# A change to a kernel

A Trainium2 kernel in raw Bass. Each change is traced through the code before it is run; then its result is given, and at the end why.

## The inputs

From the reference program:

~~~python
D_MODEL = 1024
BATCH = 1
SEQ = 2048
DEPTH = 2
DEC_BATCH = 8
DEC_SEQ = 1
PAST_LEN = 4096
PAGE_SIZE = 128
HEAD_DIM = 64
GROUP_W = D_MODEL // 4
CONV_W = GROUP_W
CONV_K = 3
RWKV_W = GROUP_W
RWKV_HEADS = RWKV_W // HEAD_DIM
LORA_W = 64
LORA_A = 64
RWKV_SHIFT_W = 3 * RWKV_W + LORA_W + LORA_A
MLA_HEADS = GROUP_W // HEAD_DIM
Q_RANK = 256
KV_RANK = 128
NOPE_DIM = 64
ROPE_DIM = 32
V_DIM = HEAD_DIM
MLA_W = MLA_HEADS * V_DIM
N_MEM = 256
MEM_HEADS = 4
MEM_W = MEM_HEADS * HEAD_DIM
D_MIX = CONV_W + RWKV_W + MLA_W + MEM_W
IN_SPLITS = (CONV_W, CONV_W, CONV_W, CONV_W, RWKV_SHIFT_W, RWKV_W, Q_RANK, KV_RANK, ROPE_DIM, MLA_W, MEM_W, MEM_W)
D_IN = 4 * CONV_W + RWKV_SHIFT_W + RWKV_W + Q_RANK + KV_RANK + ROPE_DIM + MLA_W + 2 * MEM_W
RWKV_SPLITS = (RWKV_W, RWKV_W, RWKV_W, LORA_W, LORA_A)
Q_BLOCK = 128
RMS_EPS = 1e-6
LNX_EPS = 64e-5
ROPE_BASE = 10000.0
DECAY_SCALE = 0.6065306597
MLA_SCALE = (NOPE_DIM + ROPE_DIM) ** -0.5
NEG_INF = -1e30
~~~

The reference program's inputs, by name, type and shape:

~~~text
x_prompt: float32 [1, 2048, 1024]
x_sample: float32 [8, 1, 1024]
cache_ckv: float32 [2, 320, 128, 128]
cache_krope: float32 [2, 320, 128, 32]
cache_mem_k: float32 [2, 8, 256, 4, 64]
cache_mem_v: float32 [2, 8, 256, 4, 64]
state_conv: float32 [2, 8, 2, 256]
state_rwkv_shift: float32 [2, 8, 896]
state_rwkv: float32 [2, 8, 4, 64, 64]
page_table: int32 [8, 32]
mem_prompt: float32 [1, 256, 1024]
pre_norm_g: float32 [2, 1024]
post_norm_g: float32 [2, 1024]
w_in: float32 [2, 1024, 3360]
w_out: float32 [2, 1024, 1024]
conv_w: float32 [2, 3, 256]
rwkv_mu: float32 [2, 896]
rwkv_w0: float32 [2, 256]
rwkv_w2: float32 [2, 64, 256]
rwkv_a0: float32 [2, 256]
rwkv_a2: float32 [2, 64, 256]
rwkv_k_k: float32 [2, 256]
rwkv_k_a: float32 [2, 256]
rwkv_r_k: float32 [2, 4, 64]
rwkv_lnx_g: float32 [2, 256]
rwkv_lnx_b: float32 [2, 256]
mla_q_norm_g: float32 [2, 256]
mla_w_uq: float32 [2, 256, 384]
mla_kv_norm_g: float32 [2, 128]
mla_w_uk: float32 [2, 128, 4, 64]
mla_w_uv: float32 [2, 128, 4, 64]
mem_norm_g: float32 [2, 1024]
w_mem_k: float32 [2, 1024, 256]
w_mem_v: float32 [2, 1024, 256]
~~~

## The kernel

This version passes the check below. Parts that the changes do not touch are left out, as marked.

~~~python
from contextlib import ExitStack
import concourse.bass as bass
import numpy as np
from concourse import mybir
F32 = mybir.dt.float32
BF16 = mybir.dt.bfloat16
I32 = mybir.dt.int32
ALU = mybir.AluOpType
ACT = mybir.ActivationFunctionType
AX = mybir.AxisListType.X
MULT, ADD, SUB, POW, MAX, MIN = ALU.mult, ALU.add, ALU.subtract, ALU.pow, ALU.max, ALU.min
P = 128
D = 1024
KD = D // P
L = 2
S = 2048
# ... lines 17 to 34 left out
GROUPS = [("wlal", 1792, 128), ("k", 1280, 256), ("r", 1024, 256), ("v", 1536, 256), ("ckv", 2432, 192),
          ("qd", 2176, 256), ("mq", 2848, 256), ("cx", 512, 256), ("cc", 256, 256), ("cb", 0, 256),
          ("cg", 768, 256), ("rg", 1920, 256), ("ag", 2592, 256), ("mg", 3104, 256)]
NG = len(GROUPS)
TILES = [(g, i, 128 * i, min(128, w - 128 * i)) for g, (_, _, w) in enumerate(GROUPS) for i in range((w + 127) // 128)]
NTILES = len(TILES)
BY_ACT = {"wlal", "k", "r", "v", "ckv", "qd", "mq", "cx"}
ACT_TILES = [t for t, x in enumerate(TILES) if GROUPS[x[0]][0] in BY_ACT]
LAST = [max(t for t, x in enumerate(TILES) if x[0] == g) for g in range(NG)]
DVE_TILES = [t for t, x in enumerate(TILES) if GROUPS[x[0]][0] not in BY_ACT]
OUT_ORDER = [0, 1, 4, 5, 6, 7, 2, 3]
PAIRS = [t for t, x in enumerate(TILES) if t < 17 and x[1] == 0 and GROUPS[x[0]][2] == 256]
NPAIR = len(PAIRS)
# ... lines 48 to 66 left out
def loads_of_slot(g):
    return 16 * sum(2 if GROUPS[q][1] == 0 else 1 for q in range(g % 2, g + 1, 2))
# ... lines 69 to 96 left out
class Block:
    def __init__(self, l, block, m=None, e=None):
        self.m, self.e = m, e
        self.l, self.block, self.prompt = l, block, block is not None
        self.px = l * IT + block + 1 if self.prompt else l * IT
        self.ot = l * IT + (block if self.prompt else NB)
        if self.prompt:
            self.it, self.ip, self.tok, self.n, self.tiles = l * NB + block, l * NB + block, block * T, T, 2
        else:
            self.n, self.tiles = NS, 1
        self.ns = NS if block == 0 else 0
        self.unit = l * NS + block - 1 if block else None
        self.steps = 0
        self.turns = self.prompt and block + 1 < NB
        self.last = self.prompt and block + 1 == NB
        self.bank = 0 if self.last else 4
        self.fast = bool(block)
        self.fp = l * (NB - 1) + block - 1 if self.fast else None
class Sig:
    def __init__(self, ctx, nc, name, n, base=0):
        self.h, self.n, self.base = ctx.enter_context(nc.semaphore(name)), n, base
    def at(self, it, k):
        return it * self.n + (k + self.base)
def build_program(nc, a):
    ctx = ExitStack()
    with ctx:
# ... lines 123 to 132 left out
        win = sb("win", [P, 2, KD, 256])
        wout = sb("wout", [P, 2, D])
        wsum = sb("wsum", [P, 2, 3, KD // 2, P])
# ... lines 136 to 224 left out
        winf = win[:, :, :, :].rearrange("p s k n -> p (s k n)")
# ... lines 226 to 294 left out
        s_wi = [sig(f"w_in_loaded{i}", loads_of_slot(NG - 2 + i)) for i in range(2)]
        s_pj = sig("projected", NTILES, base=1)
        s_pa = sig("projection_read", NTILES)
        s_px = sig("pair_first_bank_done", NPAIR)
        s_p1 = sig("pair_first_product_copied", NPAIR)
        s_pp = sig("pair_read", NPAIR)
        s_ws = sig("weight_sums_ready", 4 * NPAIR)
# ... lines 302 to 411 left out
        blk = ctx.enter_context(nc.Block())
        def prompt_loop(eng, body, l):
            for m in range(NB // 2):
                for e in range(2):
                    body(Block(l, m * 2 + e, m, e), m, e)
# ... lines 417 to 435 left out
        def _(sp):
# ... lines 437 to 441 left out
            def memory_loads(l):
                sl = bass.ds(l, 1)
                sp.wait_ge(s_pj.h, s_pj.at(l * NB, 0))
# ... lines 445 to 469 left out
            for l in range(L):
# ... lines 471 to 502 left out
                def block(B):
                    rope_rows(B)
                    for g in range(2 if B.block else 0, NG):
# ... lines 506 to 510 left out
                        if g == 6 and B.turns:
# ... lines 512 to 528 left out
                def in_weights(ip, g):
                    _, c0, w = GROUPS[g]
                    if g < 2:
                        sp.wait_ge(s_pj.h, s_pj.at(ip - 1, LAST[NG - 2 + g] + 1) if ip % NB else s_pj.at(ip, 0))
                    else:
                        sp.wait_ge(s_pj.h, s_pj.at(ip, LAST[g - 2] + 1))
                    w = 160 if GROUPS[g][0] == "ckv" else w
                    src = a["w_in"][sl, :, c0:c0 + w].rearrange("a (k p) n -> p (a k) n", p=P)
                    for k0, k1 in ([(0, KD)] if c0 else [(1, KD), (0, 1)]):
                        sp.dma_start(win[:, g % 2, k0:k1, 0:w], src[:, k0:k1, :]).then_inc(s_wi[g % 2].h, 16)
                def out_weights(it, ip, i):
# ... lines 540 to 542 left out
                    elif i < 4 and last:
                        sp.wait_ge(s_pj.h, s_pj.at(ip, 25))
# ... lines 545 to 552 left out
                def prompt_block(B, m, e):
# ... lines 554 to 562 left out
                    if B.turns:
# ... lines 564 to 569 left out
                    memory_rows(B.unit + 1 if B.block else l * NS, B.it)
# ... lines 571 to 595 left out
                B = Block(l, None)
# ... lines 597 to 614 left out
        def _(pe):
# ... lines 616 to 638 left out
            def tile(B, t, k0=0, k1=KD):
                g, i, c, f = TILES[t]
                bank = tile_bank(t)
                if k0 == 0:
                    if i == 0:
                        pe.wait_ge(s_wi[g % 2].h, s_wi[g % 2].at(B.ip, loads_of_slot(g)))
                    if f == 64:
                        pe.wait_ge(s_kc.h, s_kc.at(B.ip, 1))
                    if B.fast and t in (7, 8):
                        pe.wait_ge(s_pp.h, s_pp.at(B.fp, 2))
                    elif B.fast and t in (17, 18):
                        pe.wait_ge(s_pp.h, s_pp.at(B.fp, NPAIR))
# ... lines 651 to 662 left out
                if f == 64:
                    for k in range(KD):
                        for j in range(2):
                            n = P + j * B.ns
                            last = mm(PP[bank][64 * j:64 * j + 64, 0:n], win[:, g % 2, k, c:c + 64], hT[:, k, j * P:j * P + n], k == 0, k == KD - 1)
                    last.then_inc(s_pj.h, 1)
                    return
                for k in range(k0, k1):
                    last = mm(PP[bank][0:f, 0:T + B.ns], win[:, g % 2, k, c:c + f], hT[:, k, 0:T + B.ns], k == 0, k == KD - 1)
                if k1 == KD:
                    last.then_inc(s_pj.h, 1)
            def pair(B, i):
                t = PAIRS[i]
                g = TILES[t][0]
                w, x, s = win[:, g % 2], hT, wsum[:, (B.fp * NPAIR + i) % 2]
# ... lines 678 to 683 left out
                A = [[w[:, a * halfK:(a + 1) * halfK, f * P:(f + 1) * P] for a in range(2)] for f in range(2)]
                H = [[x[:, a * halfK:(a + 1) * halfK, j * P:(j + 1) * P] for j in range(2)] for a in range(2)]
                pe.wait_ge(s_wi[g % 2].h, s_wi[g % 2].at(B.ip, loads_of_slot(g)))
                if i == 1:
                    pe.wait_ge(s_pa.h, s_pa.at(B.ip, 1))
                elif i in (2, 3, 5):
                    pe.wait_ge(s_pp.h, s_pp.at(B.fp, {2: 1, 3: 3, 5: 4}[i]))
# ... lines 691 to 694 left out
                n = B.fp * NPAIR + i
                product(X, 0, A[0][0], H[0][0])
                product(X, 1, A[0][1], H[1][0])
                if i == 0:
                    pe.wait_ge(s_tc.h, s_tc.at(B.fp, 1))
                pe.wait_ge(s_ws.h, 4 * n + 2)
                product(X, 2, s[:, 0], tsum[:, 1]).then_inc(s_px.h, 1)
                decode(B.unit, t)
                product(Y, 3, A[1][1], tsum[:, 3])
                product(Y, 0, A[1][0], tsum[:, 0])
                pe.wait_ge(s_ws.h, 4 * n + 3)
                product(Y, 1, s[:, 1], tsum[:, 2])
                pe.wait_ge(s_ws.h, 4 * n + 4)
                product(Y, 2, s[:, 2], H[1][1]).then_inc(s_pj.h, 2)
                decode(B.unit, t + 1)
            def project(B):
                if 1 <= B.block <= 5:
                    pe.wait_ge(s_sbk.h, s_sbk.at(B.l, B.block))
                if B.fast:
                    tile(B, 0)
                    decode(B.unit, 0)
# ... lines 716 to 718 left out
                    decode(B.unit, 7)
                    tile(B, 8)
                    lora(B)
                    decode(B.unit, 8)
# ... lines 723 to 794 left out
            def rwkv_chunks(B):
                ip = B.ip
                if B.fast:
                    pe.wait_ge(s_pp.h, s_pp.at(B.fp, 6))
# ... lines 799 to 1033 left out
            def project_out(B):
                w = min(B.n, P)
                if B.turns:
# ... lines 1037 to 1042 left out
                for i0, k in enumerate(OUT_ORDER):
                    if B.turns and i0 == 3:
# ... lines 1045 to 1057 left out
                    if B.last and i0 < 7:
                        decode(B.unit + 1, i0 + 1)
# ... lines 1060 to 1074 left out
            def sample_step(B, i0):
                l = B.l
                if i0 == 1 and B.turns:
# ... lines 1078 to 1223 left out
            for l in range(L):
# ... lines 1225 to 1243 left out
                mm(PP[0][:, 0:NS], shn[:, 0:P], ident[0:NS, 0:NS])
                for i in range(1, 7):
                    tr(PP[0][:, i * NS:(i + 1) * NS], shn[:, i * P:(i + 1) * P], NS)
                for p in range(2):
                    tr(PP[0][:, 64 + 16 * p:80 + 16 * p], cvn[:, p * P:(p + 1) * P], 16)
                for h in range(NH):
                    last = tr(PP[2][0:64, h * P:(h + 1) * P], wukn[:, h * 64:(h + 1) * 64], P)
                last.then_inc(s_wt.h, 1)
                pe.wait_ge(s_wr.h, s_wr.at(l, 1))
                turn_x(l * IT + 1, 1)
                def block(B, m, e):
                    pe.wait_ge(s_hT.h, s_hT.at(B.px, 2))
                    project(B)
                    rwkv_chunks(B)
                    attention(B, l, m, e)
                    attention_out(B)
                    memory(B)
                    project_out(B)
                prompt_loop(lambda: pe, block, l)
                B = Block(l, None)
                unit = l * NS + NS - 1
                decode(unit, 8)
                project_sample(B, 0, (0,))
                decode(unit, 9)
                project_sample(B, 0, (1,))
                project_sample(B, 1, (0, 1))
                decode(unit, 10)
                project_sample(B, 6, (0, 1))
                decode(unit, 11)
                project_sample(B, 7, (0, 1))
                attention_out(B)
                if l + 1 < L:
                    turn_vectors(l + 1)
                pe.wait_ge(s_mix.h, s_mix.at(B.ot, 1))
                for i0 in range(2, 6):
                    project_sample(B, i0, (0, 1))
                if l + 1 < L:
                    turn_memory(l + 1)
        @blk.vector
        def _(v):
            def drain():
                v.drain()
            def scalars(ap, n):
                return ap.unsqueeze(2).broadcast_to([ap.shape[0], ap.shape[1], n])
            def inverse_roots(want, done, last, it, upto, k=1):
                last.then_inc(want.h, k)
                v.wait_ge(done.h, done.at(it, upto))
            def read_vectors(l):
                v.wait_ge(s_vt.h, s_vt.at(l, 1))
                v.tensor_copy(vec[:, :], PP[7][:, 0:NVEC]).then_inc(s_vr.h, 1)
                drain()
            def normalise_memory(l):
                for j in range(2):
                    v.wait_ge(s_mem["ss"].h, s_mem["ss"].at(l, j + 1))
                    last = v.tensor_scalar(st[:, 4 + j:5 + j], st[:, j:j + 1], 1.0 / D, EPS, MULT, ADD)
                    inverse_roots(s_mem["pw"], s_mem["pr"], last, l, j + 1)
                    v.tensor_scalar(memx[:, j, :], memx[:, j, :], st[:, 4 + j:5 + j], None, MULT).then_inc(s_mem["xn"].h, 1)
            def halves(bank, n, parts=P):
                return PP[bank][0:parts, :].rearrange("p (a t) -> p a t", a=2)[:, :, 0:n]
            def take_memory(l):
                v.wait_ge(s_mem["tp"].h, s_mem["tp"].at(l, 2))
                for i in range(4):
                    last = v.tensor_tensor(memT[:, 2 * i:2 * i + 2, :], halves(i, T), scalars(V("mn", 2 * i, 2), T), MULT)
                last.then_inc(s_mem["hT"].h, 1)
            def seen_tiles(B, k):
                v.wait_ge(s_pa.h, s_pa.at(B.ip, k))
            def token_sums(B):
                h = [[hT[:, a * 4:(a + 1) * 4, j * P:(j + 1) * P] for j in range(2)] for a in range(2)]
                v.wait_ge(s_hT.h, s_hT.at(B.px + 1, 2))
                v.wait_ge(s_wou.h, s_wou.at(B.ot, 6))
                v.tensor_tensor(tsum[:, 0], h[0][1], h[0][0], SUB)
                v.tensor_tensor(tsum[:, 2], h[1][1], h[0][1], SUB)
                drain()
# ... lines 1317 to 1337 stand in the diff
                v.wait_ge(s_p1.h, s_p1.at(B.fp, i + 1))
                v.tensor_tensor(dst[:, 0, :].rearrange("p (a t) -> p a t", a=2), X[:, 1:3, :],
                                first[i % 2].unsqueeze(1).broadcast_to([P, 2, P]), ADD)
                drain()
                v.wait_ge(s_pj.h, s_pj.at(B.ip, t + 2))
                v.tensor_tensor(partial, Y[:, 0:2, :], dst[:, 0, P:T].unsqueeze(1).broadcast_to([P, 2, P]), ADD)
                drain()
                v.tensor_tensor(dst[:, 0, P:T], Y[:, 2, :], partial[:, 0, :], ADD)
                v.tensor_tensor(dst[:, 1, 0:P], Y[:, 3, :], partial[:, 1, :], ADD)
                v.tensor_tensor(dst[:, 1, P:T], Y[:, 0, :], partial[:, 1, :], ADD).then_inc(s_pp.h, 1)
                drain()
# ... lines 1349 to 1356 stand in the diff
                cur = pr[:, a0:a1, 1:1 + n]
                d = T3[:, 0:a1 - a0, 0:n]
                v.tensor_copy(halo[:, a0:a1], pr[:, a0:a1, n:n + 1].rearrange("p a o -> p (a o)"))
                v.tensor_tensor(d, pr[:, a0:a1, 0:n], cur, SUB)
                drain()
                v.tensor_tensor(d, d, scalars(V("mu", a0, a1 - a0), n), MULT)
                drain()
                v.tensor_tensor(cur, cur, d, ADD)
                v.tensor_copy(pr[:, a0:a1, 0:1], halo[:, a0:a1].unsqueeze(2)).then_inc(s_shift.h, 1)
                drain()
            def rwkv_prepare(B):
                it, n = B.it, B.n
                kx, rx, vx = (pr[:, i:i + 2, 1:1 + n] for i in (2, 0, 4))
                t1, t2, t3, s_, a_ = (t[:, :, 0:n] for t in (T1, T2, T3, sw, aa))
                shift(B, 6, 7, 1)
                if B.block:
                    decode_operands(B.unit)
                shift(B, 2, 4, 3)
                v.tensor_tensor(t1, kx, scalars(V("kk", 0, 2), n), MULT)
                drain()
                v.tensor_tensor(t2, t1, t1, MULT).then_inc(s_sq.h, 1)
                shift(B, 0, 2, 5)
                if B.block:
                    decode_memory_scores(B.unit)
# ... lines 1381 to 1387 stand in the diff
                v.tensor_scalar(a_, a_, 0.5, 0.5, MULT, ADD)
                drain()
                for p in range(2):
# ... lines 1391 to 1399 stand in the diff
                    seen_tiles(B, 9)
                else:
# ... lines 1402 to 1407 stand in the diff
                v.wait_ge(s_sqd.h, s_sqd.at(it, 1))
                v.tensor_scalar(t2, halves(6, n), 1e-12, None, ADD)
                v.wait_ge(s_sqd.h, s_sqd.at(B.it, 2))
# ... lines 1411 to 1417 stand in the diff
                drain()
                for p in range(2):
                    v.tensor_scalar(T2[:, p, 0:n], aa[:, p, 0:n], -1.0, V("ka", p), ADD, MULT)
                drain()
                v.scalar_tensor_tensor(kx, t2, 1.0, kx, ADD, MULT)
                drain()
# ... lines 1424 to 1431 stand in the diff
                drain()
                v.tensor_tensor(b_, b_, eN[:, :, :], MULT)
                v.tensor_tensor(Kt[:, :, :], kx, eN[:, :, :], MULT)
                tt = lambda t: t.rearrange("p a (j t) -> p a j t", j=2)
                v.tensor_tensor(KR[:, :, :, 0, :], tt(T1[:, :, :]), tt(eK[:, :, :]), MULT)
                v.tensor_tensor(KR[:, :, :, 1, :], tt(rx), tt(eP[:, :, :]), MULT).then_inc(s_rt.h, 1)
                drain()
                if B.fast:
                    take_pair(B, 5, cxs)
                    take_pair(B, 6, u[:, :, 2:2 + T])
            def latents(B):
                n = B.n
                v.scalar_tensor_tensor(ckr[:, 0:n], ckr[:, 0:n], V("kn"), sqn[:, 0, 0:n], MULT, MULT)
                for t in range(2):
                    last = v.scalar_tensor_tensor(qd[:, t, 0:n], qd[:, t, 0:n], V("qn", t), sqn[:, 1, 0:n], MULT, MULT)
                last.then_inc(s_qn.h, 1)
                drain()
            def bonus(B):
                n = B.n
                v.wait_ge(s_sqd.h, s_sqd.at(B.it, 3))
                v.tensor_tensor(bon[:, :, 0:n], halves(3, n), pr[:, 4:6, 1:1 + n], MULT).then_inc(s_bor.h, 1)
            def convolve(n, taps, halves=(0, 1)):
                for p in halves:
                    v.tensor_scalar(T3[:, p, 0:n], taps[p][0], V("conv", p), None, MULT)
                    drain()
                    v.scalar_tensor_tensor(T3[:, p, 0:n], taps[p][1], V("conv", 2 + p), T3[:, p, 0:n], MULT, ADD)
                    drain()
                    v.scalar_tensor_tensor(T3[:, p, 0:n], u[:, p, 2:2 + n], V("conv", 4 + p), T3[:, p, 0:n], MULT, ADD)
            def convolution_input(B):
                if not B.fast:
                    seen_tiles(B, 17)
                v.tensor_tensor(u[:, :, 2:2 + T], u[:, :, 2:2 + T], cxs[:, :, :], MULT).then_inc(s_cv.h, 1)
            def rotary(B, part):
                cos, sin = (cs[NOPE:NOPE + RD, i:i + 1, :].broadcast_to([RD, NH, T]) for i in range(2))
                q, x = qr[NOPE:NOPE + RD, :, :], Q96[NOPE:NOPE + RD, :, :]
                if part == 0:
                    v.wait_ge(s_qpr.h, s_qpr.at(B.it, 2))
                    v.tensor_tensor(x, x, sin, MULT)
                    v.tensor_tensor(q, q, cos, MULT)
                    return
                v.tensor_tensor(x, x, q, ADD)
                v.tensor_scalar(keysT[NOPE:NOPE + RD, :, bass.ds(B.tok, T)], krr[:, :].unsqueeze(1).broadcast_to([RD, NH, T]), 1.0, None, MULT)\
                    .then_inc(s_kvd.h, 1)
            def convolution(B, part):
                if part < 2:
                    convolve(T, [[u[:, p, 0:T], u[:, p, 1:1 + T]] for p in range(2)], (part,))
                    return
                v.tensor_copy(u[:, :, 0:2], u[:, :, T:T + 2])
                seen_tiles(B, 19)
                v.tensor_tensor(mix[:, 0:2, :], mix[:, 0:2, :], T3[:, :, :], MULT)
                v.wait_ge(s_ge.h, s_ge.at(B.ip, 1))
                v.scalar_tensor_tensor(sw[:, :, :], sw[:, :, :], 1.0, aa[:, :, :], ADD, MULT)
                drain()
                v.scalar_tensor_tensor(mix[:, 0:2, :], mix[:, 0:2, :], 0.5, sw[:, :, :], MULT, MULT)
            def gate(B, i, g):
                x = mix[:, 2 + 2 * i:4 + 2 * i, :]
                v.wait_ge(s_ge.h, s_ge.at(B.ip, i + 2))
                v.scalar_tensor_tensor(x, g[:, :, :], 1.0, x, ADD, MULT)
            def rotate_keys(B):
                n = B.n
                v.wait_ge(s_cs.h, s_cs.at(B.it, 32))
                v.tensor_tensor(krp[:, 0:n], krp[:, 0:n], cs[0:RD, 1, 0:n], MULT)
                v.tensor_tensor(krr[:, 0:n], krr[:, 0:n], cs[0:RD, 0, 0:n], MULT)
                drain()
                v.tensor_tensor(krr[:, 0:n], krr[:, 0:n], krp[:, 0:n], ADD).then_inc(s_krr.h, 1)
            def rwkv_chunks(B):
                ip = B.ip
                def level_block(lev, j):
                    if lev:
                        v.wait_ge(s_q.h, s_q.at(ip, (lev - 1) * 2 + j + 1))
                    v.tensor_tensor(Om[j], An[j], mlev[:, lev + 1:lev + 2, :].broadcast_to([P, NH, 64]), MULT).then_inc(s_om.h, 1)
                for j in range(2):
                    v.wait_ge(s_gr.h, s_gr.at(ip, j + 1))
# ... lines 1505 to 1523 left out
                    v.tensor_tensor(xi, K("id64").unsqueeze(1).broadcast_to([P, 2 * NH, 64]), xi, SUB).then_inc(s_grr.h, 1)
# ... lines 1525 to 1528 left out
                for lev in range(5):
# ... lines 1530 to 1536 left out
                    for j in range(2):
                        v.wait_ge(s_xx.h, s_xx.at(ip, lev * 2 + j + 1))
                        d = PP[4 + j][:, :].rearrange("p (h t) -> p h t", t=64)
                        if lev < 4:
                            v.tensor_tensor(XI[j][:, 1, :, :], XI[j][:, 1, :, :], d[:, 4:8, :], SUB)
                        v.tensor_tensor(XI[j][:, 0, 0:2, :], XI[j][:, 0, 0:2, :], d[:, 0:2, :], SUB)
                        d = PP[2 * j][:, T:T + P].rearrange("p (h t) -> p h t", t=64)
                        v.tensor_tensor(XI[j][:, 0, 2:4, :], XI[j][:, 0, 2:4, :], d, SUB).then_inc(s_xxr.h, 1)
# ... lines 1545 to 1706 left out
            def sample_prepare(B):
# ... lines 1708 to 1712 left out
                v.tensor_tensor(sT3, shs[:, :, :], raw[:, :, :], SUB)
# ... lines 1714 to 1768 left out
            def sample_states(l, steps):
# ... lines 1770 to 1772 left out
                for i in steps:
                    spread(l, i)
                    v.wait_ge(s_spe.h, s_spe.at(l, SPE["spread"] + i))
                    for q in range(2):
# ... lines 1777 to 1784 left out
                        elif i == 2:
                            v.tensor_tensor(SW, rows, scalars(part, 64), MULT)
                            drain()
                            v.tensor_tensor(SD[q], SD[q], SW, SUB)
# ... lines 1789 to 1843 left out
            def decode_shift(n):
# ... lines 1845 to 1851 left out
                v.tensor_tensor(sd[:, 32:36], sns[:, b, :], PP[7][:, 400:404], SUB)
                v.tensor_tensor(sd[:, 40:48].rearrange("p (t h) -> p t h", t=2), sd[:, 64:72].rearrange("p (t h) -> p t h", t=2),
                                PP[7][:, 404:408].unsqueeze(1).broadcast_to([P, 2, NH]), SUB).then_inc(s_dm2.h, 1)
            def decode_finish(n):
                b = n % NS
                v.wait_ge(s_dvt.h, s_dvt.at(n, 1))
                v.tensor_tensor(fin[:, 0:4], PP[7][:, 384:388], sd[:, 48:52], ADD)
                v.tensor_tensor(fin[:, 4:8], sd[:, 48:52], sck[:, b:b + 1].broadcast_to([P, NH]), MULT)
                v.tensor_copy(mval[:, b, :, :], PP[7][:, 400:404].rearrange("p (a h) -> p a h", a=2))
                v.tensor_copy(fin[:, 8:16], PP[7][:, 388:396])
                drain()
                v.reciprocal(fin[:, 0:4], fin[:, 0:4])
                v.tensor_tensor(fin[:, 4:8], fin[:, 4:8], PP[7][:, 0:NH], ADD)
                v.tensor_tensor(msum[:, b, :, :].rearrange("p a h -> p (a h)"), fin[:, 8:12], fin[:, 12:16], ADD)
                drain()
                v.tensor_tensor(sOT[:, :, b:b + 1], fin[:, 4:8].unsqueeze(2), fin[:, 0:4].unsqueeze(2), MULT)
                drain()
# ... lines 1869 to 1877 left out
                    last = v.scalar_tensor_tensor(mm_, mm_, 0.5, t4, MULT, MULT)
                drain()
                v.tensor_copy(st[:, 47:48], st[:, 46:47]).then_inc(s_mix.h, 1)
            v.memset(st[:, 40:48], 0.0)
            v.memset(X0[:, :, :], 0.0)
            v.memset(SA[:, :, :], 0.0)
            v.memset(QRz[:, :, :], 0.0)
            v.memset(QLz[:, :], 0.0)
            v.memset(dav4[:, :], 0.0)
            drain()
            v.wait_ge(s_const.h, 32)
            for l in range(L):
                if l == 0:
                    read_vectors(0)
                v.memset(pr[:, :, 0:1], 0.0)
                v.memset(u[:, :, 0:2], 0.0)
                v.memset(BD[:, :, :], 0.0)
                drain()
                if l == 0:
                    normalise_memory(0)
                    take_memory(0)
                v.wait_ge(s_mem["kv"].h, s_mem["kv"].at(l, 2))
                for j in range(2):
                    v.tensor_copy(T1[:, j, :], PP[2 + j][:, 0:256])
                    last = v.tensor_copy(memV[:, j, :], PP[2 + j][:, 256:512])
                last.then_inc(s_mem["kvr"].h, 1)
                v.wait_ge(s_mem["kt"].h, s_mem["kt"].at(l, 1))
                v.tensor_copy(memKT[:, :, :], PP[1][:, :].rearrange("p (a m) -> p a m", a=2))
                v.wait_ge(s_wt.h, s_wt.at(l, 1))
                v.tensor_copy(wuq[:, :, :, 96:112], wuq[:, :, :, 80:96])
                v.tensor_copy(wuq[:, :, :, 112:128], wuq[:, :, :, 64:80])
                v.tensor_copy(wukT[:, :, :], PP[2][0:64, :].rearrange("p (h r) -> p h r", h=NH))
                v.tensor_copy(shs[:, :, :], PP[0][:, 0:56].rearrange("p (a b) -> p a b", a=7))
                v.tensor_copy(cvs[:, :, :, :], PP[0][:, 64:96].rearrange("p (a b k) -> p a b k", a=2, b=NS)).then_inc(s_wr.h, 1)
                v.wait_ge(s_mem["out"].h, s_mem["out"].at(l, 64))
                v.tensor_copy(st[:, 47:48], st[:, 46:47])
                drain()
                def block(B, m, e):
                    rwkv_prepare(B)
                    rwkv_chunks(B)
                    attention(B, l, m, e)
                    memory_max(B, 0)
                    memory_max(B, 1)
                    centre(B)
                    gate(B, 1, Kt)
                    memory_norm(B, 0)
                    gate_attention(B)
                    memory_norm(B, 1)
                    variance(B)
                    gate(B, 2, Bp)
                    drain()
                    memory_out(B)
                    rwkv_finish(B)
                    if B.block == 0:
                        sample_latents(B)
                    elif B.block == 1:
                        sample_prepare(B)
                    elif B.block == 2:
                        sample_states(l, (0, 1, 2))
                    elif B.block == 3:
                        sample_states(l, (3, 4))
                    elif B.block == 4:
                        sample_finish(l)
                    elif B.last:
                        v.wait_ge(s_fp.h, s_fp.at(l, 1))
                        v.tensor_copy(fst[0:7, 0:P], PP[6][0:7, 0:P])
                        v.tensor_copy(fst[0:2, P:3 * P], PP[6][0:2, P:3 * P])
                        v.tensor_copy(fst[0:HD, 3 * P:5 * P], PP[7][0:HD, 0:2 * P]).then_inc(s_fpr.h, 1)
                        decode_operands(B.unit + 1)
                        decode_memory_scores(B.unit + 1)
                        decode_max(B.unit + 1)
                        decode_shift(B.unit + 1)
                    if B.block < 5:
# ... lines 1951 to 1957 stand in the diff
                B, n = Block(l, None), l * NS + NS - 1
                decode_finish(n)
                v.tensor_copy(st[:, 47:48], st[:, 46:47]).then_inc(s_otr.h, 1)
                gate_attention(B)
                drain()
                sample_memory(l)
                if l + 1 < L:
                    read_vectors(l + 1)
                    normalise_memory(l + 1)
                    take_memory(l + 1)
                residual(B)
        @blk.scalar
        def _(act):
            ctx.enter_context(nc.allow_non_contiguous_dma(reason="rows of small states"))
            act.wait_ge(s_const.h, 32)
            for l in range(L):
                sl, sn = bass.ds(l, 1), bass.ds(l + 1, 1)
                def memory_squares(l):
                    act.wait_ge(s_mtl.h, s_mtl.at(l, 16))
                    for j in range(2):
                        act.activation(junk[:, j * D:(j + 1) * D], memx[:, j, :], ACT.Square, accum_out=st[:, j:j + 1]).then_inc(s_mem["ss"].h, 1)
                    act.drain()
                if l == 0:
                    memory_squares(0)
                def memory_out():
                    act.wait_ge(s_mem["kvr"].h, s_mem["kvr"].at(l, 1))
                    for j in range(2):
                        act.dma_start(a["mem_k"][sl, j * P:(j + 1) * P, :].rearrange("a m c -> (a m) c"), T1[:, j, :]).then_inc(s_mem["out"].h, 16)
                        act.dma_start(a["mem_v"][sl, j * P:(j + 1) * P, :].rearrange("a m c -> (a m) c"), memV[:, j, :]).then_inc(s_mem["out"].h, 16)
                def rows_of(px):
                    return xfirst if px == l * IT + 1 else xin
                def sum_squares(px, tiles=2, out=flat3(OO)):
                    if px == l * IT + 1:
                        act.wait_ge(s_xf.h, s_xf.at(l, 16))
                    else:
                        act.wait_ge(s_x.h, s_x.at(px, 16))
                    for j in range(tiles):
                        if j:
                            act.drain()
                        act.activation(out[:, 0:D], rows_of(px)[:, j, :], ACT.Square, accum_out=st[:, j:j + 1]).then_inc(s_ss.h, 2 // tiles)
                    act.drain()
                def normalise(px, j, k=1):
                    if j:
                        act.wait_ge(s_xt.h, s_xt.at(px, j))
                    act.wait_ge(s_xr.h, s_xr.at(px, j + k))
                    act.mul(xn[:, :], rows_of(px)[:, j, :], st[:, 4 + j:5 + j]).then_inc(s_xn.h, k)
                def take_h(px, j, cols, k=1, bank=6):
                    act.wait_ge(s_xt.h, s_xt.at(px, j + k))
                    w = cols.stop - cols.start
                    for dt in range(KD):
                        last = act.mul(hT[:, dt, cols], PP[bank + dt // 4][:, (dt % 4) * P:(dt % 4) * P + w], V("pre", dt))
                    last.then_inc(s_hT.h, k)
                def tile_cols(j):
                    return slice(j * P, (j + 1) * P)
                def take_tile(B, t, o):
                    f = TILES[t][3]
                    bank = tile_bank(t)
                    act.wait_ge(s_pj.h, s_pj.at(B.ip, t + 1))
                    if f == 64:
                        if B.ns:
                            act.activation(sproj[0:f, t, :], PP[bank][f:P, P:P + NS], ACT.Copy)
                        for j in range(2):
                            J = slice(j * P, (j + 1) * P)
                            act.activation(krp[:, J], PP[bank][f * j + RD:f * j + 2 * RD, 0:P], ACT.Copy)
                            last = act.activation(o[:, J], PP[bank][f * j:f * j + RD, 0:P], ACT.Copy)
                        last.then_inc(s_pa.h, 1)
                        return
                    if B.ns:
                        act.activation(sproj[0:f, t, :], PP[bank][0:f, T:T + NS], ACT.Copy)
                    tiles = {7: 7, 17: 9}.get(t, 1) if B.fast else 1
                    act.activation(o, PP[bank][0:o.shape[0], 0:T], ACT.Copy).then_inc(s_pa.h, tiles)
                def copy_first(B, i):
                    act.wait_ge(s_px.h, s_px.at(B.fp, i + 1))
                    if i >= 2:
                        act.wait_ge(s_pp.h, s_pp.at(B.fp, i - 1))
                    act.activation(first[i % 2], PP[tile_bank(PAIRS[i])][:, 0:P], ACT.Copy).then_inc(s_p1.h, 1)
                def begin(B):
# ... lines 2035 to 2037 left out
                    def take(name):
                        for t, (g, i, c, f) in enumerate(TILES):
                            if GROUPS[g][0] != name:
                                continue
                            if B.fast and t in PAIRS:
                                copy_first(B, PAIRS.index(t))
                                decode(B.unit, t)
                                decode(B.unit, t + 1)
# ... lines 2046 to 2053 left out
                            if B.block:
                                decode(B.unit, t)
# ... lines 2056 to 2145 left out
                def block(B, m, e):
                    ip = B.ip
                    begin(B)
                    if B.fast:
# ... lines 2150 to 2209 left out
                    if B.turns:
# ... lines 2211 to 2217 left out
                    if B.turns:
# ... lines 2219 to 2275 left out
                    if B.turns:
# ... lines 2277 to 2283 left out
                    elif B.last:
                        for t in range(7):
                            decode(B.unit + 1, t)
# ... lines 2287 to 2305 left out
                    act.activation(seP, ssw, ACT.Exp, scale=-DECAY).then_inc(s_sac.h, 1)
                act.wait_ge(s_vr.h, s_vr.at(l, 1))
                act.mul(nvec[:, 0:2], V("w0", 0, 2), 0.5)
                act.mul(nvec[:, 2:4], V("a0", 0, 2), 0.5)
                act.drain()
                px = l * IT
                act.wait_ge(s_mem["tp"].h, s_mem["tp"].at(l, 2))
                act.wait_ge(s_xfill.h, 16)
                sum_squares(px, 1, junk)
                normalise(px, 0, 2)
                act.wait_ge(s_xn.h, s_xn.at(px, 2))
                sum_squares(px + 1, 2, junk)
                act.wait_ge(s_xt.h, s_xt.at(px, 2))
                normalise(px + 1, 0)
                take_h(px, 0, slice(T, T + NS), 2)
                take_h(px + 1, 0, tile_cols(0), bank=4)
                normalise(px + 1, 1)
                memory_out()
                take_h(px + 1, 1, tile_cols(1))
                prompt_loop(lambda: act, block, l)
                for t in (9, 10):
                    decode(l * NS + NS - 1, t)
                if l + 1 < L:
                    memory_squares(l + 1)
                finish(Block(l, None))
        @blk.gpsimd
        def _(pool):
            pool.memset(zerof[:, :], 0.0)
            pool.memset(mhalf[:, :], -0.5)
            pool.drain()
            pool.wait_ge(s_const.h, 32)
            with nc.allow_non_contiguous_dma(reason="page numbers"):
                for s in range(4):
                    pool.dma_start(pgi[s * NPG:(s + 1) * NPG, :], a["page_table"].rearrange("b n -> n b")).then_inc(s_pg.h, 16)
            pool.wait_ge(s_pg.h, 16 * 4)
            pool.tensor_copy(pgf[:, :], pgi[:, :])
            pool.drain()
            pool.tensor_scalar(pgf[:, :], pgf[:, :], 4.0, K("sub"), MULT, ADD)
            pool.drain()
            def root(want, done, it, n, ap, k=1):
                pool.wait_ge(want.h, want.at(it, n))
                half = mhalf[0:ap.shape[0], :]
                if len(ap.shape) == 3:
                    half = half.unsqueeze(2)
                pool.tensor_tensor(ap, ap, half.broadcast_to(list(ap.shape)), POW).then_inc(done.h, k)
            def x_roots(px, tiles=2):
                k = 2 // tiles
                for j in range(tiles):
                    pool.wait_ge(s_ss.h, s_ss.at(px, j + k))
                    pool.tensor_tensor(st[:, 4 + j:5 + j], st[:, j:j + 1], zerof[:, 0:1], ADD)
                    pool.drain()
                    pool.tensor_scalar(st[:, 4 + j:5 + j], st[:, 4 + j:5 + j], 1.0 / D, EPS, MULT, ADD)
                    pool.drain()
                    pool.tensor_tensor(st[:, 4 + j:5 + j], st[:, 4 + j:5 + j], mhalf[:, :], POW).then_inc(s_xr.h, k)
            def out_roots(B):
                w, k = min(B.n, P), 2 // B.tiles
                for j in range(B.tiles):
                    root(s_pw, s_pr, B.ot, (j + 1) * k, st[0:w, 32 + j:33 + j], k)
            for l in range(L):
                def memory_roots(l):
                    for j in range(2):
                        root(s_mem["pw"], s_mem["pr"], l, j + 1, st[:, 4 + j:5 + j])
                if l == 0:
                    memory_roots(0)
                x_roots(l * IT, 1)
                x_roots(l * IT + 1)
                for q in range(5):
                    pool.tensor_scalar(idf[:, q, :], pgf[:, :], 4.0 if q < 4 else 1.0, float(q % 4), MULT, ADD)
                pool.drain()
                pool.tensor_copy(idc[:, :, :], idf[:, :, :])
                pool.tensor_scalar(pgf[:, :], pgf[:, :], float(NPHYS * 4), None, ADD)
                pool.drain()
                def gather(b, q):
# ... lines 2379 to 2388 stand in the diff
                    for q in range(3):
                        gather(B.block, q)
# ... lines 2391 to 2396 stand in the diff
                        pool.tensor_tensor(sinv, sinv, mhalf[:, :].unsqueeze(2).broadcast_to([P, 2, NS]), POW).then_inc(s_spo.h, 1)
                    out_roots(B)
                prompt_loop(lambda: pool, block, l)
                if l + 1 < L:
                    memory_roots(l + 1)
                out_roots(Block(l, None))
    return nc
_OUTS = [("xres", (L + 1, S + T, D)), ("ckv", (L, S + NS, R)), ("krope", (L, S + NS, RD)),
         ("mem_k", (L, NM, 256)), ("mem_v", (L, NM, 256)), ("conv_p", (L, 2, 256)), ("conv_s", (L, NS, 2, 256)),
         ("shift_p", (L, 896)), ("shift_s", (L, NS, 896)), ("st_p", (L, NH, HD, HD)), ("st_s", (L, NS, NH, HD, HD))]
def kernel(**inputs):
    import concourse.bacc as bacc
    import ml_dtypes
    from concourse.bass_utils import run_bass_kernel_spmd
    nc = bacc.Bacc("TRN2", target_bir_lowering=False, num_devices=1, dynamic_dma_scratch_size=4096)
    arrays = {k: np.ascontiguousarray(x) for k, x in inputs.items()}
    arrays["cst"] = constants()
    arrays["cs"] = rope_tables()
    q, c = np.arange(P)[:, None], np.arange(P)[None, :]
    arrays["fm"] = np.where(c <= q, 0.0, NEG).astype(ml_dtypes.bfloat16)
    args = {k: nc.dram_tensor(f"in_{k}", x.shape, mybir.dt.from_np(x.dtype), kind="ExternalInput").ap()
            for k, x in arrays.items()}
    for k, shape in _OUTS:
        args[k] = nc.dram_tensor(f"out_{k}", shape, F32, kind="ExternalOutput").ap()
    build_program(nc, args)
    r = run_bass_kernel_spmd(nc, [{f"in_{k}": x for k, x in arrays.items()}], core_ids=[0])
    g = {k: r.results[0][f"out_{k}"] for k, _ in _OUTS}
    return (g["xres"][L, :S][None], g["xres"][L, S:S + NS][:, None],
            g["ckv"][:, :S][:, None], g["ckv"][:, S:][:, :, None],
            g["krope"][:, :S][:, None], g["krope"][:, S:][:, :, None],
            g["mem_k"].reshape(L, 1, NM, NH, HD), g["mem_v"].reshape(L, 1, NM, NH, HD),
            g["conv_p"][:, None], g["conv_s"], g["shift_p"][:, None], g["shift_s"],
            g["st_p"][:, None], g["st_s"])
~~~

## The check

Each version is built for the chip and then run in the instruction-level simulator with its race detector on. The run must end, and the outputs must be finite and agree with the reference within bounds. A version can fail by a data race, a semaphore race, a deadlock, NaN or inf, wrong values, a read of memory that it has not written, or a refusal by the build. The simulator fills memory that was never written with NaN and refuses most reads of bytes that still belong to an earlier tile. The race detector takes semaphore waits and drains, with what follows from them, as order. Queue order serves between TensorE's matmuls and transposes, except in the row-tile case below; on another engine it does not order a compute instruction's write after an earlier compute instruction's read, whatever the distance. It also counts as data races, when nothing orders them, two engines on one PSUM bank and 32-partition quadrant, reads included; two matmuls from different row tiles of one tiling mode into one bank and quadrant; and two Pool instructions in which different Q7 cores both read or both write the same 16 partitions, the cores being counted from each operand's start partition. A wait on an engine's compute instruction covers its earlier compute instructions. Most reads of SBUF or PSUM bytes last written under another tensor's name are refused, padding included.

## Change 1, to the kernel above

~~~diff
--- before.py
+++ after.py
@@ -1317,21 +1317,6 @@
                 v.tensor_tensor(tsum[:, 1], h[1][1], tsum[:, 0], SUB)
                 drain()
                 v.tensor_tensor(tsum[:, 3], h[1][0], tsum[:, 1], SUB).then_inc(s_tc.h, 1)
-            def weight_sums(B, i):
-                g, n = TILES[PAIRS[i]][0], B.fp * NPAIR + i
-                w, s, q = win[:, g % 2], wsum[:, n % 2], 4
-                A = [[w[:, a * q:(a + 1) * q, f * P:(f + 1) * P] for a in range(2)] for f in range(2)]
-                v.wait_ge(s_wi[g % 2].h, s_wi[g % 2].at(B.ip, loads_of_slot(g)))
-                if i >= 2:
-                    v.wait_ge(s_pj.h, s_pj.at(B.ip, PAIRS[i - 2] + 2))
-                else:
-                    v.wait_ge(s_pj.h, s_pj.at(B.ip - 1, 17))
-                v.tensor_tensor(A[1][0], A[1][0], A[1][1], ADD).then_inc(s_ws.h, 1)
-                drain()
-                v.tensor_tensor(s[:, 0], A[1][0], A[0][0], SUB).then_inc(s_ws.h, 1)
-                drain()
-                v.tensor_tensor(s[:, 1], A[1][1], s[:, 0], SUB).then_inc(s_ws.h, 1)
-                v.tensor_tensor(s[:, 2], A[0][1], s[:, 0], SUB).then_inc(s_ws.h, 1)
             def take_pair(B, i, dst):
                 t = PAIRS[i]
                 X, Y = (PP[tile_bank(t + a)][:, :].rearrange("p (q t) -> p q t", q=4) for a in range(2))
@@ -1349,8 +1334,6 @@
             def shift(B, a0, a1, seen):
                 n = B.n
                 if B.fast and a1 - a0 == 2:
-                    if seen < 7:
-                        weight_sums(B, seen // 2)
                     take_pair(B, seen // 2 - 1, pr[:, a0:a1, 1:1 + n])
                 else:
                     seen_tiles(B, seen)
@@ -1381,7 +1364,6 @@
                 shift(B, 4, 6, 7)
                 if B.block:
                     decode_max(B.unit)
-                    weight_sums(B, 3)
                     decode_shift(B.unit)
                 v.wait_ge(s_lor.h, s_lor.at(it, 1))
                 v.tensor_scalar(s_, s_, 0.5, 0.5, MULT, ADD)
@@ -1391,9 +1373,6 @@
                     v.tensor_tensor_scan(Ls[:, p, :], K("scan"), sw[:, p, :], 0.0, MULT, ADD)
                 drain()
                 v.tensor_tensor(T3[:, :, :], Ls[:, :, :], sw[:, :, :], SUB).then_inc(s_sg.h, 1)
-                if B.block:
-                    weight_sums(B, 4)
-                    decode_finish(B.unit)
                 if B.fast:
                     v.wait_ge(s_co.h, s_co.at(it, 0))
                     take_pair(B, 3, qd)
@@ -1402,6 +1381,8 @@
                     seen_tiles(B, 11)
                 v.tensor_tensor(sqn[:, 0, 0:n], ckr[:, 0:n], ckr[:, 0:n], MULT)
                 v.tensor_tensor(sqn[:, 1:3, 0:n], qd[:, :, 0:n], qd[:, :, 0:n], MULT)
+                if B.block:
+                    decode_finish(B.unit)
                 drain()
                 v.tensor_tensor(sqn[:, 1, 0:n], sqn[:, 1, 0:n], sqn[:, 2, 0:n], ADD).then_inc(s_sq.h, 1)
                 rotate_keys(B)
@@ -1411,7 +1392,6 @@
                 v.tensor_scalar(sqn[:, 0, 0:n], PP[7][:, 0:n], 1.0 / R, EPS, MULT, ADD)
                 v.tensor_scalar(sqn[:, 1, 0:n], PP[7][:, T:T + n], 1.0 / 256, EPS, MULT, ADD).then_inc(s_rw.h, 1)
                 if B.fast:
-                    weight_sums(B, 5)
                     take_pair(B, 4, mq)
                 v.wait_ge(s_rd.h, s_rd.at(it, 1))
                 v.tensor_tensor(t1, t1, t2, MULT)
@@ -1424,8 +1404,6 @@
                 v.tensor_tensor(t2, rx, kx, MULT)
                 drain()
                 v.tensor_tensor(t2, t2, scalars(V("rk", 0, 2), n), MULT).then_inc(s_sq.h, 1)
-                if B.fast:
-                    weight_sums(B, 6)
                 b_ = Bp[:, :, 0:n]
                 v.tensor_tensor(b_, t1, a_, MULT)
                 v.wait_ge(s_dec.h, s_dec.at(it, 1))
@@ -1951,7 +1929,6 @@
                         drain()
                         v.tensor_copy(st[:, 47:48], st[:, 46:47]).then_inc(s_sbk.h, 1)
                     if B.turns:
-                        weight_sums(Block(l, B.block + 1), 0)
                         token_sums(B)
                     residual(B)
                 prompt_loop(lambda: v, block, l)
@@ -2379,10 +2356,31 @@
                     dst, cache, g = (pieces[q], "cache_ckv", 16) if q < 4 else (krg, "cache_krope", 4)
                     pool.indirect_dma_start(dst, None, a[cache].rearrange("l n (g k) r -> (l n g) (k r)", g=g),
                                             bass.IndirectOffsetOnAxis(ap=idc[:, q, b:b + 1], axis=0)).then_inc(s_dg[q].h, 16)
+                def weight_sums(B, i):
+                    g, n = TILES[PAIRS[i]][0], B.fp * NPAIR + i
+                    w, s, q = win[:, g % 2], wsum[:, n % 2], 4
+                    A = [[w[:, a * q:(a + 1) * q, f * P:(f + 1) * P] for a in range(2)] for f in range(2)]
+                    pool.wait_ge(s_wi[g % 2].h, s_wi[g % 2].at(B.ip, loads_of_slot(g)))
+                    if i >= 2:
+                        pool.wait_ge(s_pj.h, s_pj.at(B.ip, PAIRS[i - 2] + 2))
+                    else:
+                        pool.wait_ge(s_pj.h, s_pj.at(B.ip - 1, 17))
+                    pool.tensor_tensor(A[1][0], A[1][0], A[1][1], ADD).then_inc(s_ws.h, 1)
+                    pool.drain()
+                    pool.tensor_tensor(s[:, 0], A[1][0], A[0][0], SUB).then_inc(s_ws.h, 1)
+                    pool.drain()
+                    pool.tensor_tensor(s[:, 1], A[1][1], s[:, 0], SUB).then_inc(s_ws.h, 1)
+                    pool.tensor_tensor(s[:, 2], A[0][1], s[:, 0], SUB).then_inc(s_ws.h, 1)
                 def block(B, m, e):
+                    if B.fast:
+                        weight_sums(B, 1)
+                        weight_sums(B, 2)
                     pool.wait_ge(s_wi[0].h, s_wi[0].at(B.ip, loads_of_slot(4)))
                     pool.tensor_copy(win[:, 0, :, 160:176], win[:, 0, :, 144:160])
                     pool.tensor_copy(win[:, 0, :, 176:192], win[:, 0, :, 128:144]).then_inc(s_kc.h, 1)
+                    if B.fast:
+                        for i in range(3, NPAIR):
+                            weight_sums(B, i)
                     if B.turns:
                         x_roots(B.px + 1)
                     pool.wait_ge(s_y.h, s_y.at(B.ip, 4))
@@ -2391,6 +2389,8 @@
                     pool.wait_ge(s_mo.h, s_mo.at(B.ip, 1))
                     gather(B.block, 3)
                     gather(B.block, 4)
+                    if B.turns:
+                        weight_sums(Block(l, B.block + 1), 0)
                     step = {0: SDV["roots"], 1: SDV["key_roots"], 4: SDV["variance"]}
                     if B.block in step:
                         pool.wait_ge(s_sdv.h, s_sdv.at(l, step[B.block]))
~~~

### Trace

1. The hunks, in order.
- H1 deletes Vector's `weight_sums` (reads and writes `win`, writes `wsum`, waits `s_wi` and `s_pj`, increments `s_ws`).
- H2 deletes calls 1 and 2 in `shift`.
- H3 deletes call 3, between `decode_max` and `decode_shift`.
- H4 deletes call 4 and the early `decode_finish` (PP[7], `fin`, `sOT`).
- H5 puts `decode_finish` after the two `sqn` products.
- H6 deletes call 5, before `take_pair(B, 4, mq)`.
- H7 deletes call 6, after the third `s_sq` increment.
- H8 deletes call 0 of the next block, before `token_sums`.
- H9 defines `weight_sums` on Pool, with calls 1 and 2 before the `s_kc` copies and 3 to 6 after them.
- H10 places call 0 of the next block after gather 4.

2. Numbers. The tiles are wlal 0, k 1-2, r 3-4, v 5-6, ckv 7-8, qd 9-10, mq 11-12, cx 13-14, cc 15-16, cb 17-18, up to 26. NTILES is 27, PAIRS is [1,3,5,9,11,13,15] and NPAIR is 7. The `win` slots for i=0..6 are groups 1,2,3,5,6,7,8, so slots 1,0,1,1,0,1,0. The `wsum` slot is n%2 with n = 7·fp+i.

3. Legality. The operands are `win` and `wsum`, both SBUF, with shape [128, 4, 128] and start partition 0. Pool has no PSUM operand here. ADD and SUB with two SBUF inputs are ordinary elementwise work. Every operand starts at partition 0, so core k serves the same 16 partitions in each instruction. The different-core rule is not met between these, nor against the copies into `win`.

4. Order inside Pool. The add into `A[1][0]` is followed by a drain, then `s[:, 0]`, another drain, then `s[:, 1]` and `s[:, 2]`. The last two only read `s[:, 0]` and `win`. Do they meet the next call undrained? After i=1 (slot 0) comes i=2 (slot 1, other `wsum` slot), whose drains cover i=1. After i=2 (slot 1) come the copies into `win[:, 0, :, 160:192]`, in slot 0; i=1's reads there were drained in call 2. Call 3 then writes `win` slot 1, the slot that call 2 read. Between them stand loading DMA g=5, which waits for `s_pj` 7 tiles, and pair 2, which waited for `s_ws` 4n+4. The wait on `s_wi[1]` therefore orders it. Calls 4 to 6 follow the same chain.

5. `wsum` reuse. For i≥2 the wait is `s_pj.at(B.ip, PAIRS[i - 2] + 2)`: 3 for i=2, 5 for i=3, 7 for i=4, 11 for i=5, 13 for i=6. Each is the end of pair i-2, the last reader of that slot. For i=0 and i=1 the last readers are pairs 5 and 6 of the block before; `s_pj.at(B.ip - 1, 17)` covers tiles 0 to 16. Ordered.

6. Semaphore counts. Only Pool now increments `s_ws`, four times per call. Across blocks Pool's order is 0 (at the end of the previous block), 1, 2, ..., 6, then 0 of the next, so n rises by one. PE waits for 4n+2, 4n+3 and 4n+4. Could Pool's `s_wi` wait be met by a later load? The next load of the slot waits for the pair's `s_pj`, which needs these same `s_ws` increments. For g=4 the next load waits for tile 8, which waits for `s_kc`. Neither can run ahead of Pool.

7. Deadlock at the start of a block. Call 1 needs load g=2, issued after tile 0. Call 2 needs load g=3, after tiles 1-2, and `s_pj` 3. Pair 0 has its sums from the previous block. Pair 1 needs call 1, and pair 2 needs call 2 and `s_pp` 1, from Vector. The copies need load g=4, after tiles 3-4. Tile 8 waits for `s_kc`, which precedes call 3 in Pool order. Call 3 needs load g=5, after tiles 5-6. No call waits for a product that a later call feeds. Block 0 skips the calls; block 1's call 0 comes from block 0, where `turns` holds. Block 7 has no `turns`.

8. `x_roots(B.px + 1)` now comes after call 6, which needs tiles up to 12 and load g=8. Does PE need the next rows' roots before that? `hT` still feeds this block's projections, so its replacement cannot precede them. SP's special case for the next block stands at `if g == 6 and B.turns`. ScalarE's normalise calls inside the block are left out, but nothing printed makes pair 4 wait for `s_xr`.

9. Call 0 of the next block comes before `s_spo` and `out_roots(B)`. It waits for load g=1, which waits for `s_pj.at(ip - 1, 27)`, a finished projection. Previously Vector waited for the same load before `residual`, so that load cannot need `out_roots(B)`. It could still depend on sample work that waits for `s_spo`; the SP lines 554-569 that would show it are left out. The printed load waits only for projections.

10. Drains lost on Vector. H2: `take_pair` writes its destination, then drains before `partial`; `shift` used `T3` only after that, and still does. H3: `decode_max` now meets `decode_shift` directly, exactly as in `decode_max(B.unit + 1)` followed by `decode_shift(B.unit + 1)` in the last block, so those two need no drain between. The setup lines are left out, but both paths run the same functions. H6: the writes to `sqn` are followed by `take_pair(B, 4, mq)`, whose drains also cover `t2` before `t1 * t2`. H7: the product into `t2` is followed by `b_ = t1 * a_`, which touches neither `t2` nor its inputs' writers. Block 0 already took this path without call 6.

11. H8: `token_sums` overwrites `tsum`. From block 1 on, PE's readers include this block's pairs. `s_hT.at(B.px + 1, 2)` comes from `take_h`, which waits for the PE transposes after projection. Vector's own earlier accesses: blocks 0-4 pass a drain before the `s_sbk` copy, and blocks 5-6 add no sample work. The wait `s_wou.at(B.ot, 6)` also stands late in the block. No lost order appears.

12. H4/H5: `decode_finish` now follows `take_pair(B, 3, qd)`. It reads PP[7] columns 384:408 and 0:4. Who may overwrite that bank sooner? The `sqn` sums go to PP[7][:, 0:512], and PE needs the second `s_sq` for them. That increment still follows `decode_finish` and a drain. Pair 5 now gets its `s_pp` 4 before `decode_finish`. Its wait is for the banks pair 3 used. Pair 3 writes four 128-column quarters in each of its banks, which would have destroyed decode results in bank 7 already. `tile_bank` is left out, yet the waits (5-6 after pair 0, 9-10 after pair 2, 13-14 after pair 3) fit four rotating banks apart from 7.

13. Can `decode_finish` stall at its new place? `s_dvt` follows PE decode steps. The tail of a layer ends them with step 11, inside pair 4. Pair 4 has no `s_pp` wait in the printed list and its sums come from Pool, so PE reaches it without `decode_finish`. The inputs `sd[:, 48:52]` come from ScalarE and are ordered by the `s_dvt` wait, and `fin` is a name apart from `sqn`.

14. Weighing. The riskiest new access is Pool's in-place add into `win`, beside PE reads and the load DMAs; it is closed by the `s_wi` and `s_pj` waits with PE's `s_ws` 4n+2 to 4n+4. The remaining doubt is a cycle through left-out SP or ScalarE lines around `x_roots` and `s_spo`. Nothing printed forms one, so the forecast is that the version passes.

Verdict before the run: it passes the check (chance of passing: 77 in 100).

### Result

The version passed the check. It also gave the right result on a Trainium2 chip.

## Why change 1 passed

A near version failed with a data race:

~~~text
PsumBankConflict: PSUM bank conflict (core 0): PE WRITE(bank7) and the earlier DVE READ(bank7) both use PSUM bank 7, partitions 0-31, and nothing orders them: the earlier instruction is DVE instruction #332 and engine PE is only synchronized with DVE instructions through #326.
Prior Instruction I-23550 : DVE TensorTensor out=[dt.float32@fin_set+4:[[48, 128], [1, 4]]] in=[dt.float32@fin_set+4:[[48, 128], [1, 4]], dt.float32@bank7_set:[[512, 128], [1, 4]]] op=AluOpType.add 
[cut]
~~~

From that version to this one:

~~~diff
--- before.py
+++ after.py
@@ -1382,8 +1382,8 @@
                 v.tensor_tensor(sqn[:, 0, 0:n], ckr[:, 0:n], ckr[:, 0:n], MULT)
                 v.tensor_tensor(sqn[:, 1:3, 0:n], qd[:, :, 0:n], qd[:, :, 0:n], MULT)
-                drain()
-                v.tensor_tensor(sqn[:, 1, 0:n], sqn[:, 1, 0:n], sqn[:, 2, 0:n], ADD).then_inc(s_sq.h, 1)
                 if B.block:
                     decode_finish(B.unit)
+                drain()
+                v.tensor_tensor(sqn[:, 1, 0:n], sqn[:, 1, 0:n], sqn[:, 2, 0:n], ADD).then_inc(s_sq.h, 1)
                 rotate_keys(B)
                 v.wait_ge(s_sqd.h, s_sqd.at(it, 1))
~~~

`decode_finish` reads bank 7, including `PP[7][:, 0:NH]`, and the latent squares' sums land in that bank too: Vector later reads them as `PP[7][:, 0:n]` and `PP[7][:, T:T + n]`. TensorE's go-ahead for those sums is the second `s_sq` increment, on `v.tensor_tensor(sqn[:, 1, 0:n], ..., ADD).then_inc(s_sq.h, 1)`. Here `decode_finish(B.unit)` and `drain()` precede it, so the increment covers every bank 7 read.

The near version put the call after that increment. Its message shows DVE #332, an add into `fin` elements 4:8 reading four columns of `bank7_set`, with PE synchronised only through #326. That is `v.tensor_tensor(fin[:, 4:8], fin[:, 4:8], PP[7][:, 0:NH], ADD)`. If drains and waits carry no number, it is the sixth instruction after the increment, so #326 is the increment itself. The PE write is cut from the message; it is likely the first `sqn` sum.

The rule comes from the message and the check: two engines on one PSUM bank and quadrant need an order. The PSUM page of the Trainium skill says the same of the chip.

The move of `weight_sums` to Pool holds through the `s_wi` and `s_pj` waits before each sum and PE's waits for `4 * n + 2` to `4 * n + 4`.

The trace in hindsight. The forecast was right. Step 12 decided it: "That increment still follows `decode_finish` and a drain".

Two details in step 12 are false. "columns 384:408": `decode_finish` reads 384:396, 400:404 and 0:4; columns 404:408 belong to `decode_shift`. "four 128-column quarters in each of its banks": the calls give X quarters 0, 1, 2 and Y quarters 0 to 3, so three and four.

Step 14 ranks Pool's add as riskiest, while the near version broke at bank 7.

Steps 8, 9, 11 and 12 leaned on left-out lines: ScalarE's normalise calls inside the block, the SP lines 554-569, the transposes behind `take_h`, and `tile_bank`. The pass settles the doubted cycle through `x_roots` and `s_spo` for both simulator and chip. It shows that the simulator saw no unordered bank use, but not which banks `tile_bank` returns.

To carry over. When a block that reads a PSUM bank is moved along one engine's stream, find the increment that lets TensorE write that bank next and check that the last read still comes before it.
